# A change to a kernel

A Trainium2 kernel in raw Bass for eight cores. Each change is traced through the code before it is run; then its result is given, and at the end why.

## The inputs

From the reference program:

~~~python
D_MODEL = 1024
BATCH = 8
SEQ = 2048
DEPTH = 2
DEC_BATCH = 128
DEC_SEQ = 8
PAST_LEN = 16384
PAGE_SIZE = 128
N_MIXERS = 2
N_RET_LAYERS = (DEPTH + 1) // 2
N_SWA_LAYERS = DEPTH // 2
RET_HEADS = 4
RET_DK = D_MODEL // RET_HEADS
RET_DV = 2 * D_MODEL // RET_HEADS
RET_CHUNK = 128
ROPE_BASE = 10000.0
SWA_HEADS = 16
SWA_KV_HEADS = 2
SWA_HEAD_DIM = 64
SWA_GROUP = SWA_HEADS // SWA_KV_HEADS
WINDOW = 128
SWA_QKV_WIDTH = (SWA_HEADS + 2 * SWA_KV_HEADS) * SWA_HEAD_DIM
D_FF = -(-8 * D_MODEL // (3 * 256)) * 256
RMS_EPS = 1e-6
GN_EPS = 1e-6
NEG_INF = -1e30
kernel_name = "hybrid_retention_swa_sink_decoder_step"
def setup_inputs(seed: int = 0) -> dict:
    key = jax.random.key(seed)
    ks = jax.random.split(key, 24)
    f32 = jnp.float32
    nr, ns = N_RET_LAYERS, N_SWA_LAYERS
    def w(k, shape, fan_in):
        return jax.random.normal(k, shape, f32) * (fan_in ** -0.5)
    return {
        "x_prompt": jax.random.normal(ks[0], (BATCH, SEQ, D_MODEL), f32),
        "x_sample": jax.random.normal(ks[1], (DEC_BATCH, DEC_SEQ, D_MODEL), f32),
        "state_ret": 0.5 * jax.random.normal(ks[2], (nr, DEC_BATCH, RET_HEADS, RET_DK, RET_DV), f32),
        "cache_swa_k": jax.random.normal(ks[3], (ns, DEC_BATCH, WINDOW, SWA_KV_HEADS, SWA_HEAD_DIM), f32),
        "cache_swa_v": jax.random.normal(ks[4], (ns, DEC_BATCH, WINDOW, SWA_KV_HEADS, SWA_HEAD_DIM), f32),
        "ret_w_q": w(ks[5], (nr, D_MODEL, RET_HEADS * RET_DK), D_MODEL),
        "ret_w_k": w(ks[6], (nr, D_MODEL, RET_HEADS * RET_DK), D_MODEL),
        "ret_w_v": w(ks[7], (nr, D_MODEL, RET_HEADS * RET_DV), D_MODEL),
        "ret_w_g": w(ks[8], (nr, D_MODEL, RET_HEADS * RET_DV), D_MODEL),
        "ret_w_o": w(ks[9], (nr, RET_HEADS * RET_DV, D_MODEL), RET_HEADS * RET_DV),
        "swa_w_qkv": w(ks[10], (ns, D_MODEL, SWA_QKV_WIDTH), D_MODEL),
        "swa_b_qkv": 0.02 * jax.random.normal(ks[11], (ns, SWA_QKV_WIDTH), f32),
        "swa_w_o": w(ks[12], (ns, SWA_HEADS * SWA_HEAD_DIM, D_MODEL), SWA_HEADS * SWA_HEAD_DIM),
        "swa_b_o": 0.02 * jax.random.normal(ks[13], (ns, D_MODEL), f32),
        "swa_sinks": 0.5 * jax.random.normal(ks[14], (ns, SWA_HEADS), f32),
        "norm_mix": 1.0 + 0.02 * jax.random.normal(ks[15], (DEPTH, D_MODEL), f32),
        "norm_ffn": 1.0 + 0.02 * jax.random.normal(ks[16], (DEPTH, D_MODEL), f32),
        "ffn_w1": w(ks[17], (DEPTH, D_MODEL, D_FF), D_MODEL),
        "ffn_w3": w(ks[18], (DEPTH, D_MODEL, D_FF), D_MODEL),
        "ffn_w2": w(ks[19], (DEPTH, D_FF, D_MODEL), D_FF),
        "norm_final": 1.0 + 0.02 * jax.random.normal(ks[20], (D_MODEL,), f32),
    }
~~~

## The kernel

This version passes the check below. Parts that the changes do not touch are left out, as marked.

~~~python
import contextlib
import numpy as np
import concourse.bass as bass
import concourse.mybir as mybir
from concourse.bass_utils import run_bass_kernel_spmd
F32 = mybir.dt.float32
BF16 = mybir.dt.bfloat16
AF = mybir.ActivationFunctionType
ALU = mybir.AluOpType
NCORES = 8
D = 1024
KC = 8
SEQ = 2048
TT = 512
NPT = SEQ // TT
NS = 128
NB = 16
DS = 8
PAST = 16384
DFF = 2816
NF = DFF // 128
RH = 4
EPS = 1e-6
WSLOT = 2048
FH = NF // 2
NEG = -1e30
NWL = 6
NWF = 4
class Buf:
    __slots__ = ("name", "excl", "const", "w", "rs", "tw", "tr")
    def __init__(self, name, excl=False, const=False, pending=None):
        self.name = name
        self.excl = excl
        self.const = const
        self.w = None
        self.rs = dict(pending) if pending else {}
        self.tw = (0.0, "sp")
        self.tr = {}
class Sched:
    ENG = ("pe", "act", "dve", "pool", "sp")
    def __init__(self):
        self.ops = []
        self.cnt = {e: 0 for e in self.ENG}
        self.dcount = {}
        self.sig = set()
        self.cur = []
        self.free = {e: 0.0 for e in self.ENG}
        self.dfree = 0.0
    def op(self, eng, fn, r=(), w=(), dur=0.2, dsem=None):
        self.cur.append((eng, fn, tuple(r), tuple(w), dsem, dur))
    def take(self):
        c = self.cur
        self.cur = []
        return c
    def flush(self):
        self.commit(self.take())
    def commit(self, ops):
        self.sim(ops, True)
        for (eng, fn, r, w, dsem, dur) in ops:
            self.place(eng, fn, r, w, dsem)
# ... lines 61 to 122 left out
    def lat(self, src, eng):
        if src == eng:
            return 0.0 if eng == "pe" else 0.1
        return 0.28 if src == "pe" else 0.2
# ... lines 127 to 130 left out
        def need(key, val):
            if deps.get(key, -1) < val:
                deps[key] = val
# ... lines 134 to 173 left out
    def emit(self, nc, es):
        handles = {"pe": nc.tensor, "act": nc.scalar, "dve": nc.vector, "pool": nc.gpsimd, "sp": nc.sync}
        sems = {e: es.enter_context(nc.semaphore("s_" + e)) for e in self.ENG}
        dsems = {n: es.enter_context(nc.semaphore("d_" + n)) for n in self.dcount}
# ... lines 178 to 201 left out
def _gammas():
    h = np.arange(RH, dtype=np.float64)
    return 1.0 - np.exp2(-(5.0 + h))
# ... lines 205 to 229 left out
def _ref_rope():
    try:
        import jax
        import jax.numpy as jnp
        with jax.default_device(jax.devices("cpu")[0]):
            half = 128
            inv = 1.0 / (10000.0 ** (jnp.arange(half, dtype=jnp.float32) / half))
            pos = jnp.concatenate([jnp.arange(SEQ), PAST + (jnp.arange(NS) % DS)])
            ang = pos.astype(jnp.float32)[:, None] * inv[None, :]
            return np.asarray(jnp.cos(ang), np.float32).T, np.asarray(jnp.sin(ang), np.float32).T
    except Exception:
        f = np.float32
        half = 128
        inv = (f(1.0) / (f(10000.0) ** (np.arange(half, dtype=f) / f(half)))).astype(f)
        pos = np.concatenate([np.arange(SEQ), PAST + (np.arange(NS) % DS)]).astype(f)
        ang = (pos[:, None] * inv[None, :]).astype(f).astype(np.float64)
        return np.cos(ang).astype(f).T, np.sin(ang).astype(f).T
_CONST_CACHE = {}
CF_ID = 0
CF_KD = 128
CF_KDS = 132
CF_MC = 136
CF_MCS = 140
CF_EP = 144
CF_EPS = 148
CF_KZM = 152
CF_N = 156
CB_ID = 0
CB_ONES = 128
CB_CUR = 256
CB_NEW = 384
CB_QZM = 512
CB_MPR = 1024
CB_MSM = 1536
CB_N = 2048
SP_G = 0
SP_BQ = 40
SP_BK = 48
SP_BO = 49
SP_SINK = 57
SP_BKV = 77
SP_N = 77 + 256
def _consts():
    if "c" in _CONST_CACHE:
        return _CONST_CACHE["c"]
    i = np.arange(128)
    _, qdec_p, kdec_p, cd_p = _ref_decay(128)
    _, qdec_s, kdec_s, cd_s = _ref_decay(DS)
    cf = np.zeros((128, CF_N), np.float64)
    cf[:, CF_ID:CF_ID + 128] = np.eye(128)
    for h in range(RH):
        qp = qdec_p[:, h].astype(np.float64)
        qs = qdec_s[i % DS, h].astype(np.float64)
        cf[:, CF_KD + h] = kdec_p[:, h] / 16.0
        cf[:, CF_KDS + h] = kdec_s[i % DS, h] / 16.0
        cf[:, CF_MC + h] = 1.0 / qp / 16.0
        cf[:, CF_MCS + h] = 1.0 / qs / 16.0
        cf[:, CF_EP + h] = EPS / qp / qp
        cf[:, CF_EPS + h] = EPS / qs / qs
    for r in range(4):
        cf[:, CF_KZM + r] = (i % 32) // 8 == r
    ident = np.eye(128)
    ones = np.ones((128, 128))
    cur = (i[:, None] <= i[None, :]).astype(np.float64)
    same = (i[:, None] // DS) == (i[None, :] // DS)
    new = (same & ((i[None, :] % DS) >= (i[:, None] % DS))).astype(np.float64)
    qzm = np.zeros((128, 4, 128))
    for r in range(4):
        qzm[:, r, :] = ((i % 32) // 8 == r)[None, :]
    kk = np.arange(256)[None, :]
    qq = i[:, None]
    ok = np.where(kk < 128, kk > qq, kk - 128 <= qq)
    mpr = np.where(ok, 0.0, NEG)
    msm = np.full((128, 512), NEG)
    ti = (i % DS)[:, None]
    msm[:, 0:128] = np.where(np.arange(128)[None, :] > ti, 0.0, NEG)
    msm[:, 248:248 + DS] = np.where(np.arange(DS)[None, :] <= ti, 0.0, NEG)
    cb = np.concatenate([ident, ones, cur, new, qzm.reshape(128, -1), mpr, mpr, msm], axis=1)
    cosT, sinT = _ref_rope()
    rope = np.stack([cosT, sinT]).astype(np.float32)
    _CONST_CACHE["c"] = (cf.astype(np.float32), cb.astype(np.float32), rope, (cd_p, cd_s))
    return _CONST_CACHE["c"]
def _unit_list():
    u = []
    for h in range(RH):
        u.append((("q", h), "wq", slice(0, D), slice(h * 256, (h + 1) * 256)))
        u.append((("k", h), "wk", slice(0, D), slice(h * 256, (h + 1) * 256)))
        for n_ in ("v", "g"):
            for p_ in range(2):
                u.append(((n_, h, p_), "w" + n_, slice(p_ * 512, (p_ + 1) * 512), slice(h * 512, (h + 1) * 512)))
        for half in range(2):
            u.append((("wo", half, h), "wo", slice(h * 512, (h + 1) * 512), slice(half * 512, (half + 1) * 512)))
    for i in range(4):
        u.append((("q1", i), "wq1", slice(0, D), slice(i * 256, (i + 1) * 256)))
        u.append((("wo1", i), "wo1", slice(0, D), slice(i * 256, (i + 1) * 256)))
    u.append((("kv",), "wkv", slice(0, D), slice(0, 256)))
    for l in range(2):
        for i in range(12):
            f0, nf = _fpair(i)
            for n_ in ("w1", "w3"):
                u.append(((n_, l, i), n_ + str(l), slice(0, D), slice(f0 * 128, (f0 + nf) * 128)))
        for fh in range(2):
            for dm in range(8):
                u.append((("w2", l, fh, dm), "w2" + str(l), slice(fh * FH * 128, (fh + 1) * FH * 128), slice(dm * 128, (dm + 1) * 128)))
    return u
def _fpair(i):
    j = i % 6
    return (i // 6) * FH + 2 * j, 2 if j < 5 else 1
def _dim(s):
    return s.stop - s.start
class Arena:
    def __init__(self, t, cols):
        self.t = t
        self.cols = cols
        self.off = 0
        self.cur = []
        self.pending = {}
    def reset(self):
        for b in self.cur:
            if b.w is not None:
                k, v = b.w
                if self.pending.get(k, -1) < v:
                    self.pending[k] = v
            for k, v in b.rs.items():
                if self.pending.get(k, -1) < v:
                    self.pending[k] = v
        self.cur = []
        self.off = 0
    def buf(self, name):
        b = Buf(name, pending=self.pending)
        self.cur.append(b)
        return b
    def alloc(self, name, shape, dt):
        n = 1
        for s in shape[1:]:
            n *= s
        nb = n * (2 if dt == F32 else 1)
        nb = (nb + 15) // 16 * 16
        assert self.off + nb <= self.cols, (name, self.off, nb, self.cols)
        v = self.t[:, self.off:self.off + nb]
        self.off += nb
        if dt == F32:
            v = v.bitcast(F32)[:, :n]
        else:
            v = v[:, :n]
        if len(shape) == 3:
            v = v.rearrange("p (a b) -> p a b", a=shape[1])
        elif len(shape) == 4:
            v = v.rearrange("p (a b c) -> p a b c", a=shape[1], b=shape[2])
        elif len(shape) == 5:
            v = v.rearrange("p (a b c d) -> p a b c d", a=shape[1], b=shape[2], c=shape[3])
        return v
class Ctx:
    pass
class Pool:
    def __init__(self, ids):
        self.ids = list(ids)
        self.k = 0
        self.held = set()
    def take(self, hold=False):
        for _ in range(len(self.ids)):
            i = self.ids[self.k % len(self.ids)]
            self.k += 1
            if i not in self.held:
                if hold:
                    self.held.add(i)
                return i
        raise RuntimeError("no psum bank")
    def free(self, i):
        self.held.discard(i)
def build_program():
    nc = bass.Bass("TRN2", target_bir_lowering=False)
    def din(name, shape):
        return nc.dram_tensor(name, list(shape), F32, kind="ExternalInput").ap()
    def dout(name, shape):
        return nc.dram_tensor(name, list(shape), F32, kind="ExternalOutput").ap()
# ... lines 406 to 408 left out
    NU = len(ulist)
# ... lines 410 to 427 left out
    wbd = nc.dram_tensor("wbd", [NU, 128, WSLOT], BF16, kind="Internal").ap()
    smpd = nc.dram_tensor("smpd", [RH, 128, 1664], BF16, kind="Internal").ap()
    es = contextlib.ExitStack()
    with es:
        def sb(name, shape, dt):
            return es.enter_context(nc.sbuf_tensor(name, list(shape), dt))
# ... lines 434 to 437 left out
        cb = sb("cbt", [128, CB_N], BF16)
# ... lines 439 to 442 left out
        kT1 = sb("kT1", [128, 128 + TT], BF16)
        v1 = sb("v1", [128, 5, 2, 66], BF16)
# ... lines 445 to 448 left out
        LCOLS, FCOLS, GCOLS = 24832, 7680, 10880
# ... lines 450 to 452 left out
        banks = [es.enter_context(nc.psum_tensor(f"pb{i}", [128, 512], F32)) for i in range(8)]
# ... lines 454 to 459 left out
        def body(planL, planF, totals):
            dry = planL is None
            S = Sched()
# ... lines 463 to 475 left out
            AL, AF_, AG = Arena(arL, LCOLS), Arena(arF, FCOLS), Arena(arG, GCOLS)
            def width(ap):
                n = 1
                for k_ in ap.shape[1:]:
                    n *= k_
                return n
            def mm(out, lhsT, rhs, start, stop, r, w):
                n = width(out)
                d = 0.51 if rhs is ident_f else max(0.062, n * 0.000422)
                S.op("pe", lambda e: e.matmul(out, lhsT, rhs, start=start, stop=stop), r, w, d)
            def pc(n):
                pass
            def tr(out, in_, ident, r, w):
                S.op("pe", lambda e: e.transpose(out, in_, ident), r, w, 0.08)
            def actd(out, bias, scale):
                return 0.186 + width(out) * 0.000833 + (0 if isinstance(bias, float) else 0.093) + (0 if isinstance(scale, float) else 0.093)
            def act(out, in_, func, r, w, bias=0.0, scale=1.0):
                S.op("act", lambda e: e.activation(out=out, in_=in_, func=func, bias=bias, scale=scale), r, w, actd(out, bias, scale))
            def actacc(out, in_, func, r, w, bias, scale, acc):
                S.op("act", lambda e: e.activation(out=out, in_=in_, func=func, bias=bias, scale=scale, accum_out=acc), r, w,
                     0.2 + actd(out, bias, scale))
            def dved(n):
                return 0.155 + n * 0.00104
            def tt(out, in0, in1, op, r, w, eng="dve"):
                S.op(eng, lambda e: e.tensor_tensor(out=out, in0=in0, in1=in1, op=op), r, w, dved(width(out)))
            def stt(out, in0, scalar, in1, op0, op1, r, w):
                S.op("dve", lambda e: e.scalar_tensor_tensor(out=out, in0=in0, scalar=scalar, in1=in1, op0=op0, op1=op1), r, w, dved(width(out)))
            def ts(out, in0, s1, s2, op0, op1, r, w):
                S.op("dve", lambda e: e.tensor_scalar(out=out, in0=in0, scalar1=s1, scalar2=s2, op0=op0, op1=op1), r, w, dved(width(out)))
            def cp(out, in_, r, w):
                S.op("dve", lambda e: e.tensor_copy(out=out, in_=in_), r, w, dved(width(out)))
            def rmax(out, in_, r, w):
                S.op("dve", lambda e: e.tensor_reduce(out=out, in_=in_, axis=mybir.AxisListType.X, op=ALU.max), r, w, dved(width(in_)))
            def recip(out, in_, r, w):
                S.op("dve", lambda e: e.reciprocal(out=out, in_=in_), r, w, 0.165)
            def dma(eng, out, in_, r, w, sem):
                n = 1
                for k_ in in_.shape:
                    n *= k_
                S.op(eng, lambda e: e.dma_start(out=out, in_=in_), r, w, n * 4e-6 / 0.29 * (0.5 if sem[0] in "hb" and sem != "b" else 1.0), dsem=sem)
            def memset(eng, ap, val, w):
                S.op(eng, lambda e: e.memset(ap, val), (), w, dved(width(ap)))
            class Ring:
                def __init__(self, nm, slots, plan):
                    self.nm = nm
                    self.t = slots
                    self.b = [Buf("w" + nm) for _ in slots]
                    self.plan = plan
                    self.k = 0
                    self.rel = 0
                    self.loaded = 0
# ... lines 527 to 562 left out
                def done(self, n=1):
                    self.rel += n
                    self.fill()
            first = {}
            fresh = set()
            RL, RF = Ring("L", wrL, planL), Ring("F", wrF, planF)
# ... lines 569 to 573 left out
            PL, PF = Pool([0, 1, 2, 3]), Pool([4, 5, 6])
            P1 = Pool([0, 1, 2, 3, 4, 5, 6])
            PN = Pool([7])
            P9 = Pool([0, 1, 2, 3, 4, 5, 6, 7])
            PF4 = Pool([4, 5, 6, 7])
            def pb(P, hold=False):
                i = P.take(hold)
                return banks[i], bankb[i], i
# ... lines 582 to 591 left out
            def load_x(t):
                cx = pcx[t % 2]
                for kc in range(KC):
                    dma("sp" if t < 2 else "pool", cx.xT[:, kc, :], xin_p[kc][:, t * TT:(t + 1) * TT], [], [cx.xb[kc]], f"x{t}{kc}")
            def load_rope(t):
                dma("sp", rope[:, :, :], rope_d[:, :, t * TT:(t + 1) * TT].rearrange("c p t -> p c t"), [], [ropeb], "rope")
            def gain(gi, kc):
                return sp[:, SP_G + gi * 8 + kc:SP_G + gi * 8 + kc + 1]
            def rsq(v, y, t, scal, bufs):
                ts(t.bitcast(I32), v.bitcast(I32), 1, None, ALU.logical_shift_right, ALU.bypass, bufs, bufs)
                ts(y.bitcast(I32), t.bitcast(I32), -1, 0x5F376908, ALU.mult, ALU.add, bufs, bufs)
                for c_ in (-2 * 1.50087896, -8 * 1.50000057967):
                    if scal:
                        stt(t, y, v, y, ALU.mult, ALU.mult, bufs, bufs)
                    else:
                        tt(t, y, y, ALU.mult, bufs, bufs)
                        tt(t, t, v, ALU.mult, bufs, bufs)
                    stt(y, t, c_, y, ALU.add, ALU.mult, bufs, bufs)
            ncnt = [0]
            def norm(cx, gi, P, to_x=False, after=None):
                NT = cx.NT
# ... lines 613 to 618 left out
                def sqr(kc):
                    act(cx.hT[:, kc, :NT], cx.xT[:, kc, :NT], AF.Square, [cx.xb[kc]], [cx.hb[kc]])
# ... lines 621 to 652 left out
            def ffn(cxs, l, tanh, P, Ps=None):
                AF_.reset()
                loc = []
                for ci, cx in enumerate(cxs):
                    A = AF_ if ci == 0 else AG
# ... lines 658 to 723 left out
            def gn_gate(ob, obb, g_ap, gbuf, u_ap, ubuf, on_ap, onbuf, epc):
                si = scnt[0] % 6
                scnt[0] += 1
                st = stat[:, si, :]
                B = [statb[si]]
                S.op("dve", lambda e: e.bn_stats(out=st[:, 0:6], in_=ob), [obb], B, 0.7)
                S.op("dve", lambda e: e.bn_aggr(out=st[:, 6:8], in_=st[:, 0:6]), B, B, 0.18)
                v, y, t = st[:, 8:9], st[:, 9:10], st[:, 10:11]
                stt(on_ap, ob, st[:, 6:7], g_ap, ALU.subtract, ALU.mult, [obb, gbuf] + B, [onbuf])
                ts(v, st[:, 7:8], cf[:, epc:epc + 1], 256.0, ALU.add, ALU.mult, B + [cfb], B)
                rsq(v, y, t, True, B)
                act(u_ap, on_ap, AF.Copy, [onbuf] + B, [ubuf], scale=y)
            def layer0(cx, tile_i, P, rider=None, sfin=None, deep=False):
                NT = TT
# ... lines 738 to 770 left out
                def rot(a, b_, bb_, n, cs, sn, rb, dst, dstb):
                    if a == 0:
                        tt(tmp[:, 0, :n], b_[:, :n], cs, ALU.mult, [bb_, rb], [tmpb[0]])
                        tt(tmp[:, 2, :n], b_[:, :n], sn, ALU.mult, [bb_, rb], [tmpb[2]])
                    else:
                        tt(tmp[:, 1, :n], b_[:, :n], sn, ALU.mult, [bb_, rb], [tmpb[1]])
                        tt(tmp[:, 3, :n], b_[:, :n], cs, ALU.mult, [bb_, rb], [tmpb[3]])
                        tt(dst[0], tmp[:, 0, :n], tmp[:, 1, :n], ALU.subtract, [tmpb[0], tmpb[1]], [dstb[0]])
                        tt(dst[1], tmp[:, 2, :n], tmp[:, 3, :n], ALU.add, [tmpb[2], tmpb[3]], [dstb[1]])
                held = {}
                ctr = [0]
                def nstep():
                    ctr[0] += 1
                    return ctr[0]
# ... lines 785 to 810 left out
                def r_qk(hd, which, wu, wub):
                    sg, sgb = stg[hd % 2], stgb[hd % 2]
                    if which == 0:
                        d_, db_ = [sg[:, 0:128], sg[:, 128:256]], [sgb[0], sgb[1]]
                    else:
                        d_, db_ = [kTs[:, 0, :], kTs[:, 1, :]], kTsb
                    for a in range(2):
                        b_, bb_, _ = pb(P)
                        for kc in range(KC):
                            mm(b_[:, :NS], wu[:, kc, a * 128:(a + 1) * 128], rcx.hT[:, kc, :NS], kc == 0, kc == KC - 1, [wub, rcx.hb[kc]], [bb_])
                        rot(a, b_, bb_, NS, rope_s[:, 0, :], rope_s[:, 1, :], ropesb, d_, db_)
# ... lines 822 to 910 left out
                def tail(hd, c):
                    gs = c % 2
                    cs = slice(c * 128, (c + 1) * 128)
                    tb, tbb, _ = pb(P)
                    tbv = tb[:, :].bitcast(BF16)
                    for ec in range(4):
                        tr(tbv[:, ec * 128:(ec + 1) * 128], uu[:, gs, ec * 128:(ec + 1) * 128], ident_bf, [ub[gs], cbb], [tbb])
                    pc(4 * 64)
                    act(uT[:, hd * 4:(hd + 1) * 4, cs], tbv[:, 0:512].rearrange("p (a b) -> p a b", a=4), AF.Copy, [tbb], [uTb[hd][c]])
                wob_ = {}
                if sfin is not None:
                    SF = Ctx()
# ... lines 923 to 985 left out
                    def step(n=1):
                        while pieces and n:
                            try:
                                next(pieces[0])
                                n -= 1
                            except StopIteration:
                                pieces.pop(0)
# ... lines 993 to 1042 left out
            G = Ctx()
            def gstream():
# ... lines 1045 to 1047 left out
                NR = 4
# ... lines 1049 to 1054 left out
                KZ = AG.alloc("KZ", [128, 4, 256], BF16)
# ... lines 1056 to 1058 left out
                NUU = RH * NB * 2
                bk, bb = banks[7], bankb[7]
                def un(n):
                    h, r = divmod(n, NB * 2)
                    return h, r // 2, r % 2
                def load(n):
                    if n < NUU:
                        h, b, a = un(n)
                        dma("pool", S0[n % NR][:, :], st_in[b, h][a * 128:(a + 1) * 128, :], [], [S0b[n % NR]], f"g{n % NR}")
                def cast(n):
                    if n < NUU:
                        act(S0h[n % 2][:, :], S0[n % NR][:, :], AF.Copy, [S0b[n % NR]], [S0hb[n % 2]])
# ... lines 1071 to 1074 left out
                for n in range(NUU):
# ... lines 1076 to 1097 left out
                    if (n + 1) % (NB * 2) == 0:
# ... lines 1099 to 1101 left out
                        yield 0
                        tb, tbb, pi = pb(PF, True)
                        tbv = tb[:, :].bitcast(BF16)
                        for ec in range(4):
                            tr(tbv[:, ec * 128:(ec + 1) * 128], S0h[(n + 1) % 2][:, ec * 128:(ec + 1) * 128], ident_bf, [S0hb[(n + 1) % 2], cbb], [tbb])
                        pc(256)
                        act(uTs[:, h * 4:(h + 1) * 4, :], tbv[:, 0:512].rearrange("p (a b) -> p a b", a=4), AF.Copy, [tbb], [G.uTsb[h]])
                        if h + 1 < RH:
                            dma("sp", gq[:, :], smpd[h + 1], [smpb[h + 1]], [gqb], "gq")
# ... lines 1111 to 1114 left out
                        yield 1
                        PF.free(pi)
            def layer1(cx, tile_i, P, sctx=None):
                NT = TT
                nblk = 4
                AL.reset()
                qT1 = AL.alloc("qT1", [128, 8, NT], BF16)
                qT1b = [[AL.buf("qT1") for _ in range(nblk)] for _ in range(8)]
                oT = qT1
                pn = [AL.alloc("pn", [128, 4, 256], BF16) for _ in range(2)]
                pnb = [[AL.buf("pn") for _ in range(4)] for _ in range(2)]
                pT = [AL.alloc("pT", [128, 1024], BF16) for _ in range(2)]
                pTb = [AL.buf("pT") for _ in range(2)]
                st1 = [AL.alloc("st", [128, 32], F32) for _ in range(3)]
                st1b = [[AL.buf("st") for _ in range(8)] for _ in range(3)]
                osb = [AL.alloc("osb", [128, 1024], BF16) for _ in range(2)]
                osbb = [AL.buf("osb") for _ in range(2)]
                tok = AL.alloc("tok", [128, 2, 256], F32)
                tokb = [AL.buf("tok") for _ in range(2)]
                smp = sctx is not None
                if smp:
                    Kc = AL.alloc("Kc", [128, NB, 128], BF16)
                    Vc = AL.alloc("Vc", [128, NB, 128], BF16)
                    KcT = AL.alloc("KcT", [128, NB, 128], BF16)
                    Kcb, Vcb, KcTb = AL.buf("Kc"), AL.buf("Vc"), [AL.buf("KcT") for _ in range(2)]
                    dma("pool", Kc[:, :, :], ck.rearrange("b k c -> k b c"), [], [Kcb], "kc")
                    dma("pool", Vc[:, :, :], cv.rearrange("b k c -> k b c"), [], [Vcb], "vc")
                    qz = AL.alloc("qz", [128, NB, 2, 8, DS], BF16)
                    qzb = [AL.buf("qz") for _ in range(2)]
                    memset("dve", qz[0:64, :, 1, :, :], 0.0, [qzb[0]])
                    memset("dve", qz[64:128, :, 0, :, :], 0.0, [qzb[1]])
                    oTs = AL.alloc("oTs", [128, 8, NS], BF16)
                    oTsb = [AL.buf("oTs") for _ in range(2)]
                    kTs = AL.alloc("kTs1", [128, NS], BF16)
                    kTsb = AL.buf("kTs1")
                    vs = AL.alloc("vs1", [128, 128], BF16)
                    vsb = AL.buf("vs1")
                    ss = AL.alloc("ss", [128, 4, 256], F32)
                    ssb = AL.buf("ss")
# ... lines 1154 to 1186 left out
                for blk in range(nblk + (1 if smp else 0)):
# ... lines 1188 to 1193 left out
                    for kc in range(KC):
                        mm(bk[:, c0:256], src.hT[:, kc, cs], wu[:, kc, c0:256], kc == 0, kc == KC - 1, [wub, src.hb[kc]], [bb])
                    pc(8 * 70)
                    if last:
                        k_ = 1 if s_ else 0
                        tt(tok[:, k_, :], bk[:, 0:256], sp[:, SP_BKV:SP_BKV + 256], ALU.add, [bb, spb], [tokb[k_]])
                        if s_:
                            cp(vs[:, :], tok[:, 1, 128:256], [tokb[1]], [vsb])
                            for b in range(NB):
                                dma("sp", ks_o[b, 128 - DS:128, :], tok[b * DS:(b + 1) * DS, 1, 0:128], [tokb[1]], [], "ko")
                                dma("sp", vs_o[b, 128 - DS:128, :], tok[b * DS:(b + 1) * DS, 1, 128:256], [tokb[1]], [], "ko")
                        else:
                            dma("sp", kp_o[:, :], tok[:, 0, 0:128], [tokb[0]], [], "ko")
                            dma("sp", vp_o[:, :], tok[:, 0, 128:256], [tokb[0]], [], "ko")
                    if not s_:
                        tt(v1[:, 1 + blk, :, 0:64], bk[:, 128:256].rearrange("p (v d) -> p v d", v=2),
                           sp[:, SP_BKV + 128:SP_BKV + 256].rearrange("p (v d) -> p v d", v=2), ALU.add, [bb, spb], [v1b[1 + blk]])
                    if blk % 2 == 1:
                        yield
                RL.done()
                yield
                def small(st_, stb_, nsv, skv):
                    stt(st_[:, 4:8], st_[:, 0:4], -0.125, nsv, ALU.mult, ALU.min, [stb_[0], nskb], [stb_[1]])
                    tt(st_[:, 8:12], skv, st_[:, 4:8], ALU.add, [spb, stb_[1]], [stb_[2]])
                def q_scores(i):
                    st_, stb_ = st1[i % 3], st1b[i % 3]
                    blk, jp = i // 4, i % 4
                    w_ = 256 if tile_i * nblk + blk > 0 else 128
                    k0 = 256 - w_
                    qs = slice(blk * 128, (blk + 1) * 128)
                    bks = [pb(P) for _ in range(2)]
                    for kvh in range(2):
                        if w_ < 256:
                            for u in range(2):
                                mm(bks[kvh][0][:, u * 256:u * 256 + w_], ident_bf, cb[:, CB_MPR + k0:CB_MPR + 256], u == 0, False, [cbb, cbb2], [bks[kvh][1]])
                        else:
                            mm(bks[kvh][0][:, :], ident_bf, cb[:, CB_MPR:CB_MPR + 512], True, False, [cbb, cbb2], [bks[kvh][1]])
                    for u in range(2):
                        for kvh in range(2):
                            rows = slice(kvh * 64, (kvh + 1) * 64)
                            bk, bb, _ = bks[kvh]
                            mm(bk[:, u * 256:u * 256 + w_], qT1[rows, 2 * jp + u, qs], kT1[rows, blk * 128 + k0:blk * 128 + 256], False, u == 1,
                               [kT1b[blk + 1], kT1b[blk], qT1b[2 * jp + u][blk]], [bb])
                    pc(2 * 220 + 4 * 110)
                    for kvh in range(2):
                        bk, bb, _ = bks[kvh]
                        rmax(st_[:, kvh * 2:kvh * 2 + 2], bk[:, :].rearrange("p (a s) -> p a s", a=2)[:, :, 0:w_], [bb], [stb_[0]])
                    small(st_, stb_, nsk[:, jp * 4:jp * 4 + 4], sp[:, SP_SINK + jp * 4:SP_SINK + jp * 4 + 4])
                    for e in range(4):
                        act(pn[i % 2][:, e, 0:w_], bks[e // 2][0][:, (e % 2) * 256:(e % 2) * 256 + w_], AF.Exp, [bks[e // 2][1], stb_[1]],
                            [pnb[i % 2][e]], bias=st_[:, 4 + e:5 + e], scale=0.125)
                    act(st_[:, 16:20], st_[:, 8:12], AF.Exp, [stb_[2]], [stb_[4]])
                def q_tr(i):
                    blk, jp = i // 4, i % 4
                    nk = 2 if tile_i * nblk + blk > 0 else 1
                    tb, tbb, _ = pb(P)
                    tv = tb[:, :].bitcast(BF16).rearrange("p (k e c) -> p k e c", k=2, e=4)
                    for e in range(4):
                        for k in range(nk):
                            tr(tv[:, k, e, :], pn[i % 2][:, e, k * 128:(k + 1) * 128], ident_bf, [pnb[i % 2][e], cbb], [tbb])
                    pc(4 * nk * 62)
                    act(pT[i % 2][:, 0:nk * 512], tb[:, :].bitcast(BF16)[:, 0:nk * 512], AF.Copy, [tbb], [pTb[i % 2]])
                def q_pv(i):
                    st_, stb_ = st1[i % 3], st1b[i % 3]
                    blk, jp = i // 4, i % 4
                    nk = 2 if tile_i * nblk + blk > 0 else 1
                    ob, obb, _ = pb(P)
                    pv = pT[i % 2][:, :].rearrange("p (k e c) -> p k e c", k=2, e=4)
                    for e in range(4):
                        kvh = e // 2
                        for k in range(nk):
                            vb_ = blk + 2 - nk + k
                            mm(ob[:, e * 65:(e + 1) * 65], pv[:, k, e, :], v1[:, vb_, kvh, 0:65], e == 0 and k == 0, e == 3 and k == nk - 1,
                               [v1b[vb_], pTb[i % 2]], [obb])
                    pc(4 * nk * 62)
                    ov = ob[:, 0:260].rearrange("p (e c) -> p e c", e=4)
                    tt(st_[:, 20:24].unsqueeze(2), ov[:, :, 64:65], st_[:, 16:20].unsqueeze(2), ALU.add, [obb, stb_[4]], [stb_[5]])
                    recip(st_[:, 24:28], st_[:, 20:24], [stb_[5]], [stb_[6]])
                    os_ = osb[blk % 2][:, :].rearrange("p (j v d) -> p v j d", j=8, v=2)[:, :, 2 * jp:2 * jp + 2, :]
                    tt(os_, ob[:, 0:260].rearrange("p (v u c) -> p v u c", v=2, u=2)[:, :, :, 0:64],
                       st_[:, 24:28].rearrange("p (v u) -> p v u", v=2).unsqueeze(3).broadcast_to([128, 2, 2, 64]), ALU.mult,
                       [obb, stb_[6]], [osbb[blk % 2]])
                def q_ot(blk):
                    tb, tbb, _ = pb(P)
                    tv = tb[:, :].bitcast(BF16)
                    for j in range(8):
                        tr(tv[:, j * 128:(j + 1) * 128], osb[blk % 2][:, j * 128:(j + 1) * 128], ident_bf, [osbb[blk % 2], cbb], [tbb])
                    pc(8 * 62)
                    act(oT[:, :, blk * 128:(blk + 1) * 128], tv.rearrange("p (j c) -> p j c", j=8), AF.Copy, [tbb], [qT1b[j][blk] for j in range(8)])
                nq = 4 * nblk
                q_scores(0)
                yield
# ... lines 1286 to 1300 left out
                if smp:
# ... lines 1302 to 1309 left out
                    for i in range(4):
                        st_, stb_ = st1[i % 3], st1b[i % 3]
                        bks = []
                        for half in range(2):
                            bk, bb, _ = pb(P)
                            for u in range(2):
                                stp = 248 - 8 * (i * 4 + half * 2 + u)
                                msk = cb[:, CB_MSM:CB_MSM + 2 * stp].rearrange("p (a s) -> p a s", a=2)[:, :, 0:128]
                                mm(bk[:, u * 256:u * 256 + 256].rearrange("p (a s) -> p a s", a=2), ident_bf, msk, u == 0, False, [cbb, cbb2], [bb])
                            for u in range(2):
                                b = i * 4 + half * 2 + u
                                qv = qz[:, b, :, :, :].rearrange("p a j i -> p (a j i)")
                                mm(bk[:, u * 256:u * 256 + 128], qv, KcT[:, b, :], False, False, [qzb[0], qzb[1], KcTb[b // 8]], [bb])
                                mm(bk[:, u * 256 + 128:u * 256 + 256], qv, kTs[:, :], False, u == 1, [qzb[0], qzb[1], kTsb], [bb])
                            pc(8 * 110)
                            rmax(st_[:, half * 2:half * 2 + 2], bk[:, :].rearrange("p (a s) -> p a s", a=2), [bb], [stb_[0]])
                            bks.append((bk, bb))
                        small(st_, stb_, nsk[:, 16:20], sp[:, SP_SINK + 16:SP_SINK + 20])
                        for e in range(4):
                            actacc(ss[:, e, :], bks[e // 2][0][:, (e % 2) * 256:(e % 2) * 256 + 256], AF.Exp, [bks[e // 2][1], stb_[1]],
                                   [ssb, stb_[3]], st_[:, 4 + e:5 + e], 0.125, st_[:, 12 + e:13 + e])
                        act(st_[:, 16:20], st_[:, 8:12], AF.Exp, [stb_[2]], [stb_[4]])
                        yield
                        tt(st_[:, 20:24], st_[:, 12:16], st_[:, 16:20], ALU.add, [stb_[3], stb_[4]], [stb_[5]])
                        recip(st_[:, 24:28], st_[:, 20:24], [stb_[5]], [stb_[6]])
                        for e in range(4):
                            ts(pn[i % 2][:, e, :], ss[:, e, :], st_[:, 24 + e:25 + e], None, ALU.mult, ALU.bypass, [ssb, stb_[6]], [pnb[i % 2][e]])
                        yield
                        tb, tbb, _ = pb(P)
                        tv = tb[:, :].bitcast(BF16).rearrange("p (k e c) -> p k e c", k=2, e=4)
                        for e in range(4):
                            for k in range(2):
                                tr(tv[:, k, e, :], pn[i % 2][:, e, k * 128:(k + 1) * 128], ident_bf, [pnb[i % 2][e], cbb], [tbb])
                        pc(8 * 62)
                        act(pT[i % 2][:, :], tb[:, :].bitcast(BF16), AF.Copy, [tbb], [pTb[i % 2]])
                        yield
                        ob, obb, _ = pb(P)
                        mm(ob[:, :], vs[:, :], pT[i % 2][:, 512:1024], True, False, [vsb, pTb[i % 2]], [obb])
                        for e in range(4):
                            mm(ob[:, e * 128:(e + 1) * 128], Vc[:, i * 4 + e, :], pT[i % 2][:, e * 128:(e + 1) * 128], False, e == 3, [Vcb, pTb[i % 2]], [obb])
                        pc(700)
                        for kvh in range(2):
                            rows = slice(kvh * 64, (kvh + 1) * 64)
                            cp(oTs[rows, :, i * 32:(i + 1) * 32].rearrange("p j (b i) -> p b j i", i=DS),
                               ob[rows, :].rearrange("p (b a j i) -> p b a j i", b=4, a=2, j=8)[:, :, kvh, :, :], [obb], [oTsb[kvh]])
                        yield
                for u in range(4):
                    wu, wub = RL.get(("wo1", u))
                    for dd in range(2):
                        kc = u * 2 + dd
                        bk, bb, _ = pb(P)
                        for j in range(8):
                            mm(bk[:, :NT], wu[:, j, dd * 128:(dd + 1) * 128], oT[:, j, :], j == 0, j == 7, [wub] + qT1b[j], [bb])
                        pc(8 * 512 * .43)
                        stt(cx.xT[:, kc, :NT], bk[:, :NT], sp[:, SP_BO + kc:SP_BO + kc + 1], cx.xT[:, kc, :NT], ALU.add, ALU.add,
                            [bb, spb, cx.xb[kc]], [cx.xb[kc]])
                        if smp:
                            bk, bb, _ = pb(P)
                            for j in range(8):
                                mm(bk[:, :NS], wu[:, j, dd * 128:(dd + 1) * 128], oTs[:, j, :], j == 0, j == 7, [wub] + oTsb, [bb])
                            pc(8 * 128 * .5)
                            stt(sctx.xT[:, kc, :], bk[:, :NS], sp[:, SP_BO + kc:SP_BO + kc + 1], sctx.xT[:, kc, :], ALU.add, ALU.add,
                                [bb, spb, sctx.xb[kc]], [sctx.xb[kc]])
# ... lines 1373 to 1375 left out
            def sample_ctx():
                c_ = Ctx()
                c_.NT = NS
                c_.xT = AG.alloc("xs", [128, KC, NS], F32)
                c_.hT = AG.alloc("hs", [128, KC, NS], BF16)
                c_.xb = [AG.buf("xs") for _ in range(KC)]
                c_.hb = [AG.buf("hs") for _ in range(KC)]
                dma("sp", c_.xT[:, :, :], xin_s[:, :, :], [], c_.xb, "xs")
                return c_
            SC = Ctx()
            def sfin():
                uTs, uTsb = G.uTs, G.uTsb
                keep_off = AG.off
                AGcur, AG.cur = AG.cur, []
                AG.cur = [b for b in AGcur if b not in uTsb]
                AG.reset()
                AG.cur = list(uTsb)
                AG.off = 16 * NS
                SC.c = sample_ctx()
                return SC.c, uTs, uTsb
            def chain(*gs):
                for g in gs:
                    yield from g
            def fin(t, P):
                cx = pcx[t % 2]
                def after(kc):
                    dma("sp", yout_p[kc][:, t * TT:(t + 1) * TT], cx.xT[:, kc, :], [cx.xb[kc]], [], "yout")
                return norm(cx, 4, P, to_x=True, after=after)
            def ffnp(t, l, tanh, P, s=False):
                return ffn([pcx[t % 2], SC.c] if s else [pcx[t % 2]], l, tanh, P)
            def snorm(gi, P, after=None):
                yield from norm(SC.c, gi, P, to_x=after is not None, after=after)
            def sout(kc):
                dma("sp", yout_s[:, kc, :], SC.c.xT[:, kc, :], [SC.c.xb[kc]], [], "yout")
            def swap(t, P):
                load_x(t)
                yield
                yield from norm(pcx[t % 2], 0, P)
            def nm(t, gi, P):
                return norm(pcx[t % 2], gi, P)
            class Stream:
                def __init__(self, gen, begin, end):
                    self.gen, self.begin, self.end = gen, begin, end
                    self.prog = 0.0
                    self.ops = None
                    self.tok = None
                    self.live = True
                    self.peek()
                def peek(self):
                    try:
                        self.tok = next(self.gen)
                        self.ops = S.take()
                    except StopIteration:
                        self.live = False
                        self.tok = None
                        self.ops = S.take()
            SPREAD = 0.25
# ... lines 1433 to 1436 left out
                def gdone():
                    nun[0] += gen.tok or 0
                    S.commit(gen.ops)
                    gen.peek()
# ... lines 1441 to 1489 left out
            def first_x1():
                load_x(1)
                yield
                yield from norm(pcx[1], 0, PN)
# ... lines 1494 to 1513 left out
        _, rec, res = body(None, None, None)
        _, _, res2 = body(rec["L"], rec["F"], res)
        S, rec3, _ = body(rec["L"], rec["F"], res2)
        S.emit(nc, es)
    return nc
_CACHE = {}
# ... lines 1520 to 1550 left out
    cf32, cb, rope, _ = _consts()
# ... lines 1552 to 1562 left out
def kernel(**inputs):
# ... lines 1564 to 1568 left out
    R = res.results
# ... lines 1570 to 1577 left out
    vs = np.concatenate([R[c]["vs"].reshape(NB, 128, 2, 64) for c in range(NCORES)])[None].astype(f)
    return (y_prompt, y_sample, srp, srs, kp, vp, ks, vs)
~~~

## The check

Each version is built for the chip and then run in the instruction-level simulator with its race detector on. The run must end, and the outputs must be finite and agree with the reference within bounds. A version can fail by a data race, a semaphore race, a deadlock, NaN or inf, wrong values, a read of memory that it has not written, or a refusal by the build. The simulator fills memory that was never written with NaN and refuses most reads of bytes that still belong to an earlier tile.

## Change 1, to the kernel above

~~~diff
--- before.py
+++ after.py
@@ -261,7 +261,9 @@
 CB_QZM = 512
 CB_MPR = 1024
 CB_MSM = 1536
-CB_N = 2048
+CB_SEL = 2048
+CB_PRV = 2176
+CB_N = 2304
 SP_G = 0
 SP_BQ = 40
 SP_BK = 48
@@ -296,15 +298,13 @@
     qzm = np.zeros((128, 4, 128))
     for r in range(4):
         qzm[:, r, :] = ((i % 32) // 8 == r)[None, :]
-    kk = np.arange(256)[None, :]
-    qq = i[:, None]
-    ok = np.where(kk < 128, kk > qq, kk - 128 <= qq)
-    mpr = np.where(ok, 0.0, NEG)
+    mpr = np.tile(np.where(i[None, :] <= i[:, None], 0.0, NEG), (1, 4))
+    sel = (i[None, :] > i[:, None]).astype(np.float64)
     msm = np.full((128, 512), NEG)
     ti = (i % DS)[:, None]
     msm[:, 0:128] = np.where(np.arange(128)[None, :] > ti, 0.0, NEG)
     msm[:, 248:248 + DS] = np.where(np.arange(DS)[None, :] <= ti, 0.0, NEG)
-    cb = np.concatenate([ident, ones, cur, new, qzm.reshape(128, -1), mpr, mpr, msm], axis=1)
+    cb = np.concatenate([ident, ones, cur, new, qzm.reshape(128, -1), mpr, msm, sel, sel.T], axis=1)
     cosT, sinT = _ref_rope()
     rope = np.stack([cosT, sinT]).astype(np.float32)
     _CONST_CACHE["c"] = (cf.astype(np.float32), cb.astype(np.float32), rope, (cd_p, cd_s))
@@ -1124,7 +1124,7 @@
                 pn = [AL.alloc("pn", [128, 4, 256], BF16) for _ in range(2)]
                 pnb = [[AL.buf("pn") for _ in range(4)] for _ in range(2)]
                 pT = [AL.alloc("pT", [128, 1024], BF16) for _ in range(2)]
-                pTb = [AL.buf("pT") for _ in range(2)]
+                pTkb = [[AL.buf("pT") for _ in range(2)] for _ in range(2)]
                 st1 = [AL.alloc("st", [128, 32], F32) for _ in range(3)]
                 st1b = [[AL.buf("st") for _ in range(8)] for _ in range(3)]
                 osb = [AL.alloc("osb", [128, 1024], BF16) for _ in range(2)]
@@ -1218,41 +1218,45 @@
                 def q_scores(i):
                     st_, stb_ = st1[i % 3], st1b[i % 3]
                     blk, jp = i // 4, i % 4
-                    w_ = 256 if tile_i * nblk + blk > 0 else 128
-                    k0 = 256 - w_
+                    two = tile_i * nblk + blk > 0
                     qs = slice(blk * 128, (blk + 1) * 128)
-                    bks = [pb(P) for _ in range(2)]
-                    for kvh in range(2):
-                        if w_ < 256:
-                            for u in range(2):
-                                mm(bks[kvh][0][:, u * 256:u * 256 + w_], ident_bf, cb[:, CB_MPR + k0:CB_MPR + 256], u == 0, False, [cbb, cbb2], [bks[kvh][1]])
-                        else:
-                            mm(bks[kvh][0][:, :], ident_bf, cb[:, CB_MPR:CB_MPR + 512], True, False, [cbb, cbb2], [bks[kvh][1]])
-                    for u in range(2):
-                        for kvh in range(2):
-                            rows = slice(kvh * 64, (kvh + 1) * 64)
-                            bk, bb, _ = bks[kvh]
-                            mm(bk[:, u * 256:u * 256 + w_], qT1[rows, 2 * jp + u, qs], kT1[rows, blk * 128 + k0:blk * 128 + 256], False, u == 1,
-                               [kT1b[blk + 1], kT1b[blk], qT1b[2 * jp + u][blk]], [bb])
-                    pc(2 * 220 + 4 * 110)
-                    for kvh in range(2):
-                        bk, bb, _ = bks[kvh]
-                        rmax(st_[:, kvh * 2:kvh * 2 + 2], bk[:, :].rearrange("p (a s) -> p a s", a=2)[:, :, 0:w_], [bb], [stb_[0]])
+                    bc, bcb, _ = pb(P)
+                    sides = [(bc, bcb, 128)]
+                    if two:
+                        bp, bpb, _ = pb(P)
+                        sides = [(bp, bpb, 0)] + sides
+                    else:
+                        mm(bc[:, :], ident_bf, cb[:, CB_MPR:CB_MPR + 512], True, False, [cbb, cbb2], [bcb])
+                    for bk, bb, k0 in sides:
+                        for u in range(2):
+                            for kvh in range(2):
+                                rows = slice(kvh * 64, (kvh + 1) * 64)
+                                e = kvh * 2 + u
+                                mm(bk[:, e * 128:(e + 1) * 128], qT1[rows, 2 * jp + u, qs], kT1[rows, blk * 128 + k0:blk * 128 + k0 + 128],
+                                   two and e == 0, e == 3, [kT1b[blk + k0 // 128], qT1b[2 * jp + u][blk]], [bb])
+                    cv_ = bc[:, :].rearrange("p (e s) -> p e s", e=4)
+                    if two:
+                        sel = cb[:, CB_SEL:CB_SEL + 128].bitcast(mybir.dt.uint16).unsqueeze(1).broadcast_to([128, 4, 128])
+                        pv_ = bp[:, :].rearrange("p (e s) -> p e s", e=4)
+                        S.op("dve", lambda e: e.copy_predicated(out=cv_, mask=sel, data=pv_), [bpb, cbb2, bcb], [bcb], dved(512))
+                    rmax(st_[:, 0:4], cv_, [bcb], [stb_[0]])
                     small(st_, stb_, nsk[:, jp * 4:jp * 4 + 4], sp[:, SP_SINK + jp * 4:SP_SINK + jp * 4 + 4])
                     for e in range(4):
-                        act(pn[i % 2][:, e, 0:w_], bks[e // 2][0][:, (e % 2) * 256:(e % 2) * 256 + w_], AF.Exp, [bks[e // 2][1], stb_[1]],
+                        act(pn[i % 2][:, e, 0:128], bc[:, e * 128:(e + 1) * 128], AF.Exp, [bcb, stb_[1]],
                             [pnb[i % 2][e]], bias=st_[:, 4 + e:5 + e], scale=0.125)
                     act(st_[:, 16:20], st_[:, 8:12], AF.Exp, [stb_[2]], [stb_[4]])
                 def q_tr(i):
                     blk, jp = i // 4, i % 4
-                    nk = 2 if tile_i * nblk + blk > 0 else 1
                     tb, tbb, _ = pb(P)
-                    tv = tb[:, :].bitcast(BF16).rearrange("p (k e c) -> p k e c", k=2, e=4)
+                    tv = tb[:, 0:256].bitcast(BF16).rearrange("p (e c) -> p e c", e=4)
                     for e in range(4):
-                        for k in range(nk):
-                            tr(tv[:, k, e, :], pn[i % 2][:, e, k * 128:(k + 1) * 128], ident_bf, [pnb[i % 2][e], cbb], [tbb])
-                    pc(4 * nk * 62)
-                    act(pT[i % 2][:, 0:nk * 512], tb[:, :].bitcast(BF16)[:, 0:nk * 512], AF.Copy, [tbb], [pTb[i % 2]])
+                        tr(tv[:, e, :], pn[i % 2][:, e, 0:128], ident_bf, [pnb[i % 2][e], cbb], [tbb])
+                    pv = pT[i % 2][:, :].rearrange("p (k e c) -> p k e c", k=2, e=4)
+                    for k in range(2):
+                        if k == 0 and tile_i * nblk + blk == 0:
+                            continue
+                        m0 = (CB_PRV, CB_CUR)[k]
+                        tt(pv[:, k, :, :], tv, cb[:, m0:m0 + 128].unsqueeze(1).broadcast_to([128, 4, 128]), ALU.mult, [tbb, cbb2], [pTkb[i % 2][k]])
                 def q_pv(i):
                     st_, stb_ = st1[i % 3], st1b[i % 3]
                     blk, jp = i // 4, i % 4
@@ -1263,8 +1267,8 @@
                         kvh = e // 2
                         for k in range(nk):
                             vb_ = blk + 2 - nk + k
-                            mm(ob[:, e * 65:(e + 1) * 65], pv[:, k, e, :], v1[:, vb_, kvh, 0:65], e == 0 and k == 0, e == 3 and k == nk - 1,
-                               [v1b[vb_], pTb[i % 2]], [obb])
+                            mm(ob[:, e * 65:(e + 1) * 65], pv[:, k + 2 - nk, e, :], v1[:, vb_, kvh, 0:65], e == 0 and k == 0, e == 3 and k == nk - 1,
+                               [v1b[vb_], pTkb[i % 2][k + 2 - nk]], [obb])
                     pc(4 * nk * 62)
                     ov = ob[:, 0:260].rearrange("p (e c) -> p e c", e=4)
                     tt(st_[:, 20:24].unsqueeze(2), ov[:, :, 64:65], st_[:, 16:20].unsqueeze(2), ALU.add, [obb, stb_[4]], [stb_[5]])
@@ -1341,12 +1345,12 @@
                             for k in range(2):
                                 tr(tv[:, k, e, :], pn[i % 2][:, e, k * 128:(k + 1) * 128], ident_bf, [pnb[i % 2][e], cbb], [tbb])
                         pc(8 * 62)
-                        act(pT[i % 2][:, :], tb[:, :].bitcast(BF16), AF.Copy, [tbb], [pTb[i % 2]])
+                        act(pT[i % 2][:, :], tb[:, :].bitcast(BF16), AF.Copy, [tbb], pTkb[i % 2])
                         yield
                         ob, obb, _ = pb(P)
-                        mm(ob[:, :], vs[:, :], pT[i % 2][:, 512:1024], True, False, [vsb, pTb[i % 2]], [obb])
+                        mm(ob[:, :], vs[:, :], pT[i % 2][:, 512:1024], True, False, [vsb] + pTkb[i % 2], [obb])
                         for e in range(4):
-                            mm(ob[:, e * 128:(e + 1) * 128], Vc[:, i * 4 + e, :], pT[i % 2][:, e * 128:(e + 1) * 128], False, e == 3, [Vcb, pTb[i % 2]], [obb])
+                            mm(ob[:, e * 128:(e + 1) * 128], Vc[:, i * 4 + e, :], pT[i % 2][:, e * 128:(e + 1) * 128], False, e == 3, [Vcb] + pTkb[i % 2], [obb])
                         pc(700)
                         for kvh in range(2):
                             rows = slice(kvh * 64, (kvh + 1) * 64)
~~~

### Trace

1. Hunks in order.
- Constants: `CB_SEL = 2048`, `CB_PRV = 2176`, `CB_N = 2304`; `cbt` grows by 256 bf16 columns.
- `_consts`: `mpr` becomes a causal [128,128] mask tiled 4 times; `sel` and `sel.T` are appended to `cb`.
- `pTb` becomes `pTkb`, two Bufs for each `pT` slot.
- `q_scores`: banks are now `bc` (current keys) and `bp` (previous keys), each with four 128-column regions `e`. New start flags, a new `copy_predicated`, one `rmax`, `Exp` over 128 columns.
- `q_tr`: four transposes into `tb[:, 0:256]`; two DVE `tt` replace the ACT copy into `pT`.
- `q_pv`: the index of `pv` and `pTkb` is `k + 2 - nk`.
- Sample path: `pTb[i % 2]` becomes the list `pTkb[i % 2]`.

2. Constant layout. ident 0, ones 128, cur 256, new 384, qzm 512..1024, mpr 1024..1536 (4 x 128), msm 1536..2048, sel 2048..2176, sel.T 2176..2304. The total 2304 equals `CB_N`. The growth is 512 bytes per partition; the SBUF total cannot be formed from the printed lines. The load of `cb` and the column ranges of `cbb` and `cbb2` are left out.

3. Order and flags of the score matmuls. The loops are `for u` outside, `for kvh` inside, with `e = kvh * 2 + u`. The issue order is:
- u=0, kvh=0: e=0, operands on partitions 0:64, columns 0:128
- u=0, kvh=1: e=2, partitions 64:128, columns 256:384
- u=1, kvh=0: e=1, partitions 0:64, columns 128:256
- u=1, kvh=1: e=3, partitions 64:128, columns 384:512

Are the accumulation flags sound? With `two`, `two and e == 0` puts start on the first matmul of each bank. The Trainium skill, PSUM — Partial Sum Buffer, says that flag clears the written-bits of the whole bank on the quadrants written; the output spans 128 partitions, so e=2, 1, 3 find clear bits on their own columns and overwrite. For i=0 (tile 0, blk 0) the mask matmul over `bc[:, :]` starts, sets all 512 columns, and the four score matmuls add onto it. The flags give the intended sums.

4. Which part of the PE array does each of these matmuls use? `rows = slice(kvh * 64, (kvh + 1) * 64)` selects `qT1[rows, ...]` and `kT1[rows, ...]`, so the contraction is 64 deep. The Trainium skill, TensorE: Matmul & The Clock Gate, says the row position of a tile follows the start partition of the operands, that matmuls start and end in program order, and that matmuls in distinct row groups run concurrently, starting a few ns apart. So kvh=0 is the row tile at 0 and kvh=1 the row tile at 64, and program order does not keep them apart in time.

5. Which bank does each row tile write? Before the change: `bk, bb, _ = bks[kvh]`, one bank per kvh, so each row tile owned a bank. After it: `mm(bk[:, e * 128:(e + 1) * 128], ...)` with `bk` fixed by `for bk, bb, k0 in sides`, outside the kvh loop. For i=0 all four land in `bc`. For i=4 (blk 1) `bp` takes e=0, 2, 1, 3 and then `bc` does the same; i=15 (blk 3, jp 3) is alike, with key columns 384:512 and 512:640 of `kT1`, inside its 640. In every trip, neighbours on PE alternate row tile 0, 64, 0, 64 into one bank, on all four quadrants, 128 fp32 columns each. The PSUM page states that different row tiles cannot access one bank at the same time, that software must synchronise them, and that two such writes into one bank and quadrant raised the collision error at 4 or more fp32 columns per matmul; it says of collisions generally that a different address in the bank does not help.

6. Does a line order e=0 before e=2? Both declare only `[bb]` as written, and no other instruction stands between them in the op list. `place` and `emit` are left out, so the wait rule for PE after PE is not printed. The printed part of the scheduler charges no latency for that pair: `return 0.0 if eng == "pe" else 0.1`. That is the timing model, not the wait rule. The diff adds no wait, drain or full-array matmul between the row tiles. On the printed lines, two row tiles write one bank with nothing but queue order, first at i=0 of tile 0.

7. `copy_predicated(out=cv_, mask=sel, data=pv_)`. Is each operand legal? `cv_` is fp32 PSUM, a 4-byte write; `pv_` is the PSUM data; `sel` is SBUF, bf16 1.0 seen as uint16 0x3F80, non-zero, 0.0 as zero. All start at partition 0. `data` is the single PSUM input tensor named; whether the destination also counts as an input, the Trainium skill does not say, so a build refusal stays open as a minor risk. The lists `[bpb, cbb2, bcb]` and `[bcb]` tie it to both matmul groups and to `rmax` and the `Exp` reads.

8. Values of the merge. `sel[q, k]` is 1 for k > q. The old mask kept previous keys with `kk > qq` and current keys with `kk - 128 <= qq`. These sets are complementary over 128 columns: query 5 takes current keys 0..5 and previous keys 6..127. `rmax(st_[:, 0:4], cv_, ...)` gives columns in order e = kvh*2+u, as the old `st_[:, kvh * 2:kvh * 2 + 2]` did. The merge matches the old window.

9. `q_tr`. `tb[:, 0:256]` as bf16 is 512 columns, 4 x 128, all written by the four transposes of `pn[..., 0:128]`, which `Exp` wrote. After the transpose the partition is the key. `cur[k, q]` is k <= q and `sel.T[k, q]` is k > q, so k=0 keeps previous keys and k=1 current keys. Each `tt` has one PSUM and one SBUF input. `CB_CUR` at column 256 is read under `cbb2`; which Buf covers that column is in lines left out.

10. `q_pv`. For nk=1 the index is 0+2-1 = 1, the half that `q_tr` wrote, with `vb_ = blk + 1`; the skipped half 0 is not read. For nk=2 the indices are 0 and 1 with `vb_` = blk, blk+1. Both Bufs are written before they are read.

11. Sample path. The ACT copy writes all of `pT[i % 2]` under both Bufs, and the matmuls read under both, so it is ordered against the prompt uses. No `pTb` remains in the printed lines.

12. Weighing. Constants, masks, flags and indices trace to the right values. The fault in steps 4 to 6 occurs in every call of `q_scores`, beginning with the first: row tiles 0 and 64 write one PSUM bank, where the old `bks[kvh]` kept them apart. A refusal of `copy_predicated` would come earlier, at the build, but is only possible and no stated rule forbids it. The forecast is a PSUM bank conflict between TensorE row tiles, reported as a data race.

Verdict before the run: it fails with a data race (chance of passing: 24 in 100).

### Result

The version failed with a data race.

~~~text
PsumBankConflict: PSUM bank conflict (core 0): PE WRITE(pb1) and the earlier PE WRITE(pb1) both use PSUM bank 1, partitions 0-31, and nothing orders them: the earlier instruction is PE instruction #2564 and engine PE is only synchronized with PE instructions through #2538. PSUM collision: two Tensor Engine matmuls from different row tiles (stationary operands at SBUF partitions 0 and 64, tiling mode 64x128) write the same PSUM bank quadrant (partitions 0-127 and 0-127) without ordering. The PE array runs different row tiles of one tiling mode concurrently; on trn2 this is NRT error 1004 (PSUM_COLLISION) at 4 or more fp32 columns per matmul and silently wrong sums at 1-2 columns.
Prior Instruction I-6196 :  PE Matmult out=[dt.float32@pb1_set:[[512, 128], [1, 128]]] in=[dt.bfloat16@kT1_set+128:[[640, 64], [1, 128]], dt.bfloat16@arL_set:[[24832, 64], [1, 128]]] start_tensor_calc=False stop_tensor_calc=False tile_size=(64, 128) tile_position=(0, 0) 
Current Instruction I-6197 :  PE Matmult out=[dt.float32@pb1_set+256:[[512, 128], [1, 128]]] in=[dt.bfloat16@kT1_set+41088:[[640, 64], [1, 128]], dt.bfloat16@arL_set+1589248:[[24832, 64], [1, 128]]] start_tensor_calc=False stop_tensor_calc=False tile_size=(64, 128) tile_position=(64, 0) 
~~~

## Trying a fix

Steps 4 to 6 found this fault. The message's I-6196 (kT1 rows from partition 0, pb1) and I-6197 (rows from 64, pb1+256) are e=0 and e=2 of i=0, both start=False after the mask. PE is synchronized only through #2538, before #2564. Each row tile needs its own bank.

~~~diff
--- before.py
+++ after.py
@@ -1221,27 +1221,27 @@
                     two = tile_i * nblk + blk > 0
                     qs = slice(blk * 128, (blk + 1) * 128)
-                    bc, bcb, _ = pb(P)
-                    sides = [(bc, bcb, 128)]
-                    if two:
-                        bp, bpb, _ = pb(P)
-                        sides = [(bp, bpb, 0)] + sides
-                    else:
-                        mm(bc[:, :], ident_bf, cb[:, CB_MPR:CB_MPR + 512], True, False, [cbb, cbb2], [bcb])
-                    for bk, bb, k0 in sides:
-                        for u in range(2):
-                            for kvh in range(2):
-                                rows = slice(kvh * 64, (kvh + 1) * 64)
-                                e = kvh * 2 + u
-                                mm(bk[:, e * 128:(e + 1) * 128], qT1[rows, 2 * jp + u, qs], kT1[rows, blk * 128 + k0:blk * 128 + k0 + 128],
-                                   two and e == 0, e == 3, [kT1b[blk + k0 // 128], qT1b[2 * jp + u][blk]], [bb])
-                    cv_ = bc[:, :].rearrange("p (e s) -> p e s", e=4)
-                    if two:
-                        sel = cb[:, CB_SEL:CB_SEL + 128].bitcast(mybir.dt.uint16).unsqueeze(1).broadcast_to([128, 4, 128])
-                        pv_ = bp[:, :].rearrange("p (e s) -> p e s", e=4)
-                        S.op("dve", lambda e: e.copy_predicated(out=cv_, mask=sel, data=pv_), [bpb, cbb2, bcb], [bcb], dved(512))
-                    rmax(st_[:, 0:4], cv_, [bcb], [stb_[0]])
+                    k0 = 0 if two else 128
+                    bks = [pb(P) for _ in range(2)]
+                    if not two:
+                        for bk, bb, _ in bks:
+                            mm(bk[:, :], ident_bf, cb[:, CB_MPR:CB_MPR + 512], True, False, [cbb, cbb2], [bb])
+                    for u in range(2):
+                        for kvh in range(2):
+                            rows = slice(kvh * 64, (kvh + 1) * 64)
+                            bk, bb, _ = bks[kvh]
+                            mm(bk[:, u * 256 + k0:(u + 1) * 256], qT1[rows, 2 * jp + u, qs], kT1[rows, blk * 128 + k0:blk * 128 + 256],
+                               two and u == 0, u == 1, [kT1b[blk + 1], kT1b[blk], qT1b[2 * jp + u][blk]], [bb])
+                    def merge(out, mask, data, bb):
+                        S.op("dve", lambda e: e.copy_predicated(out=out, mask=mask, data=data), [cbb2, bb], [bb], dved(256))
+                    for kvh in range(2):
+                        bk, bb, _ = bks[kvh]
+                        sv = bk[:, :].rearrange("p (a s) -> p a s", a=2)
+                        if two:
+                            sel = cb[:, CB_SEL:CB_SEL + 128].bitcast(mybir.dt.uint16).unsqueeze(1).broadcast_to([128, 2, 128])
+                            merge(sv[:, :, 128:256], sel, sv[:, :, 0:128], bb)
+                        rmax(st_[:, kvh * 2:kvh * 2 + 2], sv[:, :, 128:256], [bb], [stb_[0]])
                     small(st_, stb_, nsk[:, jp * 4:jp * 4 + 4], sp[:, SP_SINK + jp * 4:SP_SINK + jp * 4 + 4])
                     for e in range(4):
-                        act(pn[i % 2][:, e, 0:128], bc[:, e * 128:(e + 1) * 128], AF.Exp, [bcb, stb_[1]],
+                        act(pn[i % 2][:, e, 0:128], bks[e // 2][0][:, (e % 2) * 256 + 128:(e % 2) * 256 + 256], AF.Exp, [bks[e // 2][1], stb_[1]],
                             [pnb[i % 2][e]], bias=st_[:, 4 + e:5 + e], scale=0.125)
                     act(st_[:, 16:20], st_[:, 8:12], AF.Exp, [stb_[2]], [stb_[4]])
~~~

Within a trip each kvh writes only its own bank, so row tiles 0 and 64 do not share one there; two banks per trip, as in the passing kernel. Start on u=0 clears the bank and u=1 overwrites its own columns. The merge stays, with disjoint previous and current columns inside one bank, and its helper binds the views. The risk is a second fault not yet reached: `copy_predicated` on PSUM, or how the left-out load of `cb` covers the appended masks. A pass is more likely. Chance of passing: 77 in 100.

The patched version passed the check.

The pass confirms that one bank per `kvh` removes the reported conflict and that `copy_predicated` works within one bank; the patched version was not run on a chip. It cures the fault. It gives up the grouping of banks by current and previous keys: where `two` holds, one merge becomes two, and each trip takes two `rmax` instead of one. "Each row tile needs its own bank" is too strong: a wait between the tiles would also do. "Start on u=0 clears the bank and u=1 overwrites its own columns" holds only where `two` holds; in block 0 of tile 0 the mask matmul has the start flag, and the scores of both `u` add onto the mask. No other printed place needs mending.

## Why change 1 failed

The rule stands in the message and in the Trainium skill, PSUM — Partial Sum Buffer: matmuls of different row tiles of one tiling mode must not write one bank and quadrant at the same time, and software has to order them. The passing kernel alternated the same row tiles, protected by `bk, bb, _ = bks[kvh]`. A chip would be harmed: at 128 fp32 columns that page gives error 1004 (not run on a chip).

The trace in hindsight. The forecast was right. Step 5 decided it, on the row tiles of step 4. Step 6 rested on `place` and `emit`, which are left out; the message settles that no wait separates the two matmuls. Its "first at i=0" is confirmed: `start_tensor_calc=False` on the e=0 matmul means that `two` is false, so block 0 of tile 0, and the `arL` offset 0, column 0 of `qT1`, fixes jp 0. The build accepted `copy_predicated` with PSUM output and PSUM data, which closes the doubt of step 7 for the build; the patched version keeps that form, two operands of one bank, and passes. Steps 2 and 9 rested on the left-out load of `cb` and the ranges of `cbb` and `cbb2`; the patched version keeps those reads, and that pass settles the simulator only.

To carry over. When a change regroups matmul outputs among PSUM banks, list for each bank the start partition of the operands of every matmul that writes it, and the output quadrants. Matmuls from different row tiles (here partitions 0 and 64) of one tiling mode that would write the same quadrant of one bank need separate banks or an ordering between them, such as a wait; disjoint columns and program order do not protect them.
